# A change to a kernel

A Trainium2 kernel in raw Bass. Each change is traced through the code before it is run; then its result is given, and at the end why.

## The inputs

From the reference program:

~~~python
D_MODEL = 1024
BATCH = 1
SEQ = 1024
DEPTH = 2
DEC_BATCH = 8
DEC_SEQ = 16
PAST_LEN = 256
CHUNK = 64
META = 16
N_HEADS = 16
HEAD_DIM = 64
N_KV_A = 2
WINDOW = 128
WIN_CHUNKS = WINDOW // CHUNK
N_KV_B = 1
N_IDX_HEADS = 8
IDX_DIM = 64
TOPK_MAX = 256
Q_BLOCK = 128
D_FF = 2816
CONV_W = 3
NUM_BUCKETS = 32
MAX_DISTANCE = 128
EPS = 1e-6
N_A = (DEPTH + 1) // 2
N_B = DEPTH // 2
QKV_A = (N_HEADS + 2 * N_KV_A) * HEAD_DIM
QKV_B = (N_HEADS + 2 * N_KV_B) * HEAD_DIM
IN_B = QKV_B + N_IDX_HEADS * IDX_DIM + IDX_DIM + N_IDX_HEADS
SPLIT_B = (N_HEADS * HEAD_DIM, (N_HEADS + N_KV_B) * HEAD_DIM, QKV_B,
           QKV_B + N_IDX_HEADS * IDX_DIM, QKV_B + N_IDX_HEADS * IDX_DIM + IDX_DIM)
kernel_name = "hybrid_swa_sink_dsa_convffn_stream_step"
_drawn_inputs = setup_inputs
def setup_inputs(seed: int = 0) -> dict:
    key = jax.random.key(seed)
    ks = jax.random.split(key, 32)
    f32 = jnp.float32
    nbuf = min(WINDOW, PAST_LEN)
    def nrm(k, shape, scale=1.0):
        return jax.random.normal(k, shape, f32) * scale
    return {
        "x_prompt": nrm(ks[0], (BATCH, SEQ, D_MODEL)),
        "x_sample": nrm(ks[1], (DEC_BATCH, DEC_SEQ, D_MODEL)),
        "cache_meta_k_a": nrm(ks[2], (N_A, DEC_BATCH, META, N_KV_A, HEAD_DIM)),
        "cache_meta_v_a": nrm(ks[3], (N_A, DEC_BATCH, META, N_KV_A, HEAD_DIM)),
        "cache_win_k_a": nrm(ks[4], (N_A, DEC_BATCH, nbuf, N_KV_A, HEAD_DIM)),
        "cache_win_v_a": nrm(ks[5], (N_A, DEC_BATCH, nbuf, N_KV_A, HEAD_DIM)),
        "cache_meta_k_b": nrm(ks[6], (N_B, DEC_BATCH, META, N_KV_B, HEAD_DIM)),
        "cache_meta_v_b": nrm(ks[7], (N_B, DEC_BATCH, META, N_KV_B, HEAD_DIM)),
        "cache_k_b": nrm(ks[8], (N_B, DEC_BATCH, PAST_LEN, N_KV_B, HEAD_DIM)),
        "cache_v_b": nrm(ks[9], (N_B, DEC_BATCH, PAST_LEN, N_KV_B, HEAD_DIM)),
        "cache_kidx_b": nrm(ks[10], (N_B, DEC_BATCH, PAST_LEN, IDX_DIM)),
        "state_conv": nrm(ks[11], (DEPTH, DEC_BATCH, CONV_W - 1, D_FF)),
        "meta_tokens": nrm(ks[12], (META, D_MODEL)),
        "rpe_table": nrm(ks[13], (NUM_BUCKETS, N_HEADS), 0.5),
        "g_attn": 1.0 + nrm(ks[14], (DEPTH, D_MODEL), 0.01),
        "g_ffn": 1.0 + nrm(ks[15], (DEPTH, D_MODEL), 0.01),
        "g_final": 1.0 + nrm(ks[16], (D_MODEL,), 0.01),
        "w_qkv_a": nrm(ks[17], (N_A, D_MODEL, QKV_A), D_MODEL ** -0.5),
        "sinks_a": nrm(ks[18], (N_A, N_HEADS), 0.5),
        "w_o_a": nrm(ks[19], (N_A, N_HEADS * HEAD_DIM, D_MODEL), (N_HEADS * HEAD_DIM) ** -0.5),
        "w_in_b": nrm(ks[20], (N_B, D_MODEL, IN_B), D_MODEL ** -0.5),
        "w_o_b": nrm(ks[21], (N_B, N_HEADS * HEAD_DIM, D_MODEL), (N_HEADS * HEAD_DIM) ** -0.5),
        "w_gate": nrm(ks[22], (DEPTH, D_MODEL, D_FF), D_MODEL ** -0.5),
        "w_up": nrm(ks[23], (DEPTH, D_MODEL, D_FF), D_MODEL ** -0.5),
        "conv_w": nrm(ks[24], (DEPTH, CONV_W, D_FF), CONV_W ** -0.5),
        "conv_b": nrm(ks[25], (DEPTH, D_FF), 0.01),
        "w_down": nrm(ks[26], (DEPTH, D_FF, D_MODEL), D_FF ** -0.5),
    }
def setup_inputs(seed=0):
    import zlib
    import numpy as np
    out = dict(_drawn_inputs(seed))
    spreads = {}
    factors = {'g_attn': 2.943, 'g_ffn': 2.876, 'g_final': 5.714, 'sinks_a': 7.798, 'conv_b': 3.336}
    for name, (base, spread) in spreads.items():
        noise = np.random.default_rng([zlib.crc32(name.encode()), seed]).standard_normal(out[name].shape)
        drawn = base * np.exp(spread * noise) if base else spread * noise
        out[name] = __import__('jax').numpy.asarray(drawn.astype(out[name].dtype))
    for name, factor in factors.items():
        out[name] = (out[name] * factor).astype(out[name].dtype)
    return out
~~~

## The kernel

This version passes the check below. Parts that the changes do not touch are left out, as marked.

~~~python
from contextlib import ExitStack
import numpy as np
import concourse.bass as bass
from concourse import mybir
F32 = mybir.dt.float32
F32R = mybir.dt.float32r
I32 = mybir.dt.int32
I16 = mybir.dt.int16
U16 = mybir.dt.uint16
BF16 = mybir.dt.bfloat16
ALU = mybir.AluOpType
ACT = mybir.ActivationFunctionType
P = 128
D_MODEL = 1024
SEQ = 1024
META = 16
DEC_BATCH = 8
DEC_SEQ = 16
# ... lines 19 to 22 left out
HD = 64
# ... lines 24 to 28 left out
CONV_W = 3
# ... lines 30 to 32 left out
BIG = 1e30
KT = D_MODEL // P
FT = D_FF // P
SAMPLE = DEC_BATCH * DEC_SEQ
MAIN = META + SEQ
# ... lines 38 to 45 stand in the diff
FLEN = 384
SUB = DEC_BATCH * (2 + DEC_SEQ)
CW = META + BAND
# ... lines 49 to 79 left out
def build(nc, a, out):
    with ExitStack() as ctx:
# ... lines 82 to 124 left out
        R = rreg["rms_scale"]
# ... lines 126 to 130 left out
        hreg = region(
# ... lines 132 to 158 left out
        XH, XL = x12["xh"], x12["xl"]
        first = XL[:, :, META + 512:META + 512 + 288].bitcast(F32)
        x3 = region(
# ... lines 162 to 172 left out
        q, OH = x3["q"], x3["oh"]
        x4 = region(
            4 * (3 * T + 1024) + 96,
            [("ga", [P, GA], F32), ("ac", [P, GA], F32), ("gb", [P, T], F32)],
            [("sq0", [P, T], F32), ("sq1", [P, T], F32), ("acc", [P, T], F32)],
            [("skip_t0", [P, T], F32), ("skip_t1", [P, T], F32), ("skip_t2", [P, T], F32), ("brow", [HEADS, FLEN], F32)],
            [("kt0", [P, T], F32), ("kt1", [P, T], F32), ("vf", [P, T], F32),
# ... lines 180 to 187 left out
        def psum(name, shape, at=None):
# ... lines 189 to 193 left out
        with ExitStack() as st:
            ps = [psum(f"ps_gemm{i}", [P, NCH, 512], st) for i in range(2)]
# ... lines 196 to 208 left out
        evac = [sem("gemm_out0"), sem("gemm_out1")]
# ... lines 210 to 240 left out
        for kind, c0, n in proj_a:
# ... lines 242 to 245 left out
        C_FFA = len(chunks)
        C_PB = C_FFA + 3 * FT
        C_WOB = C_PB + len(proj_b)
        C_FFB = C_WOB + KT
        chunk_src = dict(enumerate(chunks))
        for i, (kind, c0, n) in enumerate(proj_b):
# ... lines 252 to 256 left out
        J_FFA = J_WOA + KT
        J_PB = J_FFA + 12 * (FT // 2)
        J_WOB = J_PB + len(proj_b)
# ... lines 260 to 282 left out
            return jb + (0, 8, 8, 9, 10, 11)[k]
        def cols(t):
# ... lines 285 to 294 stand in the diff
        G_END_A = G_KV_A + 4
# ... lines 296 to 303 left out
        G_FIN = G_CTX_B + 6
# ... lines 305 to 335 left out
        def plan_groups(layer, j0, v0):
            at, load, j, v = [], {"dve": 0.0, "act": 0.0}, j0, v0
# ... lines 338 to 363 left out
        AT = (AT_A, AT_B)
# ... lines 365 to 471 left out
        def score_counts():
            got, count = [[], []], 0
            for layer in range(2):
                for i in range(NU):
                    t = UNITS[i]["t"]
                    two = layer and t is not None and 3 <= t < 6
# ... lines 478 to 482 left out
        ki_dup = sem("index_keys_both_halves")
# ... lines 484 to 501 left out
        p_scaled = sem("projections_scaled")
        masks = sem("masks_done")
        kb_dup = sem("k_b_both_halves")
# ... lines 505 to 518 left out
        def final_bank(n):
            ja, jb = (J_FIN - 2) % 2, (J_FIN - 1) % 2
            ga, gb = (G_FIN + 7) % 2, (G_FIN + 8) % 2
# ... lines 522 to 527 left out
        kdup = sem("k_both_halves")
# ... lines 529 to 568 left out
        def wait_at(eng, s, value, per, i):
            if i is None:
                eng.wait_ge(s, value)
            else:
                eng.wait_ge(s, value + per * i)
# ... lines 574 to 580 stand in the diff
                ac = x4["ac"]
                act.activation(ac[:, 0:GA - 2], ac[:, 0:GA - 2], ACT.Gelu_apprx_tanh).then_inc(gel_done, 1)
                wait_at(act, evac[ju % 2], ju // 2 + 1, 6, i)
                if jd is not None:
                    wait_at(act, mm_done, jd, 12, i)
                copy(x3["gu_hi"][:, u, :], x4["gb"][:]).then_inc(guh_done, 1)
            F0 = l * FT
            for u in range(2):
                tile(F0 + u, u, None, j0 + 1 + 2 * u, j0)
            with act.Fori(0, FT // 2 - 2) as i:
                for u in range(2):
                    tile(F0 + 2 + u, u, i, j0 + 4 + 9 + 2 * u, j0 + 4 + 9)
            jb = j0 + 4 + 12 * (FT // 2 - 2)
            for u in range(2):
                tile(F0 + FT - 2 + u, u, None, jb + 9 + 2 * u, jb + 9)
        def ffn_dve(dve, l, j0):
# ... lines 597 to 605 stand in the diff
                return slice(f, f + 1) if i is None else bass.ds(f, 1)
            def gate_take(F, u, j, i):
                cc = convc[u]
# ... lines 609 to 620 stand in the diff
                dve.tensor_copy(gs[:, :, 0:2], cc[:, 0:16].rearrange("p (b w) -> p b w", b=DEC_BATCH)).then_inc(cc_done, 1)
                wait_at(dve, evac[j % 2], j // 2 + 1, 6, i)
                wait_at(dve, cc_done, 2 * F + 2, 4, i)
                dve.tensor_copy(cs[:, fs, 0:2], ga[:, MAIN:MAIN + 2].unsqueeze(1))
                dve.tensor_copy(cs[:, fs, 2:18].rearrange("p a (b w) -> p (a b) w", w=2), gs[:, :, DEC_SEQ:])
                dve.tensor_scalar(x4["ac"][:, 0:GA - 2], ga[:, 0:GA - 2], cc[:, 16:17], cc[:, 19:20],
                                  ALU.mult, ALU.add).then_inc(conv_step, 1)
            def tap_next(F, u, w, i):
                cc, ac = convc[u], x4["ac"][:, 0:GA - 2]
                wait_at(dve, conv_step, 3 * F + w, 6, i)
                dve.scalar_tensor_tensor(ac, ga[:, w:w + GA - 2], cc[:, 16 + w:17 + w], ac, ALU.mult, ALU.add).then_inc(conv_step, 1)
            def gate(F, u, j, i):
                gate_take(F, u, j, i)
                tap_first(F, u, j, i)
# ... lines 635 to 641 stand in the diff
                dve.tensor_tensor(ac[:, 0:MAIN], ac[:, 0:MAIN], R[:, 0:MAIN], ALU.mult)
                dve.tensor_tensor(acs, acs, Rs, ALU.mult).then_inc(ac_scaled, 1)
# ... lines 644 to 653 stand in the diff
                                  ALU.subtract).then_inc(gul_done, 1)
            if x0:
                dve.memset(gb[:, 0:x0], 0.0).then_inc(pad_ga, 1)
            dve.memset(ga[:, 0:2 + x0], 0.0).then_inc(pad_ga, 1)
            dve.memset(gb[:, T - 2:T], 0.0).then_inc(pad_ga, 1)
            dve.wait_ge(pad_ga, 3 * l + 2)
            gate(F0, 0, j0, None)
            up(F0, 0, j0 + 1, None)
            gate(F0 + 1, 1, j0 + 2, None)
            up(F0 + 1, 1, j0 + 3, None)
            jb = j0 + 4
            g_ctx = G_CTX_B if l else G_CTX_A
            def take_ctx(gi0):
                for gi in (gi0, gi0 + 1):
# ... lines 668 to 670 left out
                    dve.tensor_copy(x3["ctx_rows"][:, 4 * gi * P:4 * gi * P + n], tb[g % 2][0:18, 0:n]).then_inc(tr_out[g % 2], 1)
# ... lines 672 to 764 left out
        def _(sp):
# ... lines 766 to 773 left out
            def load_ffn(l, c0):
                gate, up = a["w_gate"][l], a["w_up"][l]
# ... lines 776 to 800 left out
            sp.dma_start(x3["grow"][0:2], a["g_attn"]).then_inc(gains_in, 16)
            sp.dma_start(x3["grow"][2:4], a["g_ffn"]).then_inc(gains_in, 16)
            sp.dma_start(x3["grow"][4:5], a["g_final"].rearrange("(a d) -> a d", a=1)).then_inc(gains_in, 16)
# ... lines 804 to 809 left out
            for l in range(2):
                sp.dma_start(x3["crow"][0:16, l, :], a["state_conv"][l].rearrange("b w f -> (b w) f")).then_inc(const_in, 16)
                sp.dma_start(x3["crow"][16:19, l, :], a["conv_w"][l]).then_inc(const_in, 16)
                sp.dma_start(x3["crow"][19:20, l, :], a["conv_b"][l:l + 1]).then_inc(const_in, 16)
            sp.dma_start(x3["tab"][:], a["rpe_table"]).then_inc(const_in, 16)
            sp.dma_start(x3["bsel"][:], a["c_bucket"]).then_inc(const_in, 16)
# ... lines 816 to 819 left out
            for g in range(KV_A):
                for p in range(2):
                    for h2 in range(4):
                        hd = 8 * g + 2 * h2 + p
                        r = slice(64 * g + 16 * h2, 64 * g + 16 * h2 + 16)
# ... lines 825 to 829 left out
            sp.wait_ge(tr_out[1], 12)
# ... lines 831 to 838 stand in the diff
            S = P * FLEN
            def stream_bias_a(g, p):
                for h2 in range(4):
                    hd = 8 * g + 2 * h2 + p
                    r = slice(64 * g + 16 * h2, 64 * g + 16 * h2 + 16)
# ... lines 844 to 905 left out
            for par in range(2):
                sp.wait_ge(evac[par], (J_PB - par + 1) // 2)
# ... lines 908 to 912 left out
            sp.wait_ge(mm_done, J_PB)
            sp.dma_start(x3["to_stream"][:], a["c_to_stream"]).then_inc(tos_in, 16)
# ... lines 915 to 920 left out
                load_ki(b)
# ... lines 922 to 928 stand in the diff
            kitok = hreg["kitok"]
# ... lines 930 to 933 left out
            for p in range(2):
                for h2 in range(IDX_HEADS // 2):
                    r0 = 64 * p + 16 * h2
                    sp.dma_start(x3["wi_rows"][r0:r0 + 16, :], bass.AP(
                        tensor=wi_dram.tensor, offset=2 * h2 + p, ap=[[IDX_HEADS, 16], [16 * IDX_HEADS, DEC_BATCH]]),
                        allow_slow_non_contiguous=True).then_inc(wi_in, 16)
            for c in range(C_PB + 5, C_PB + 8):
# ... lines 941 to 948 left out
                            tensor=bias_dram.tensor, offset=(2 * h2 + p) * S + o, ap=[[FLEN - 1, 16], [1, n]])).then_inc(sbb_in, 16)
# ... lines 950 to 956 stand in the diff
            for kv, (ip, im, isam) in enumerate(((6, 9, 14), (7, 10, 15))):
                d = slice(HD * kv, HD * (kv + 1))
# ... lines 959 to 961 left out
            def load_stream(b):
                if b >= 1:
                    sp.wait_ge(p_tr, KEY_GROUP[1][STREAM_AT[b - 1]]["j"] + 1)
                for dst, src in ((hreg["sb_kc"][:], a["cache_meta_k_b"][0, b, :, 0]),
                                 (hreg["sb_k"][:], a["cache_k_b"][0, b, :, 0].rearrange("(a p) d -> p a d", p=P))):
# ... lines 967 to 971 left out
                for h2 in range(8):
                    sp.dma_start(hreg["mask_s"][16 * h2:16 * h2 + 16, :],
                                 hreg["sc_s"][16 * b:16 * b + 16, 0:272]).then_inc(mask_in, 16)
# ... lines 975 to 983 left out
            sp.wait_ge(mm_done, J_WOB)
# ... lines 985 to 993 left out
            for c in range(C_WOB + 3, C_FFB):
                if c == C_WOB + 5:
                    sp.wait_ge(p_mul, 2 * NU)
                    for m in range(KT):
                        sp.dma_start(h[:, m, :], park_dram[:, m * T:(m + 1) * T]).then_inc(back[m], 16)
# ... lines 999 to 1012 left out
        def _(pool):
# ... lines 1014 to 1024 left out
            def add_one(m, k):
# ... lines 1026 to 1028 left out
                pool.tensor_tensor(x4["acc"][:], x4["acc"][:], x4["sq0"][:], ALU.add).then_inc(acc_done, 1)
# ... lines 1030 to 1050 left out
            def split_output(layer, i):
# ... lines 1052 to 1060 left out
                pool.tensor_copy(dst(OH), o).then_inc(p_ohi, 1)
                pool.wait_ge(p_ohi, m + 1)
                pool.tensor_tensor(dst(XL), o, dst(OH).bitcast(F32), ALU.subtract).then_inc(p_out, 1)
# ... lines 1064 to 1082 left out
            def add_stream_masks(i):
# ... lines 1084 to 1086 left out
                if b >= 0:
                    pool.wait_ge(mask_in, 16 * 8 * (b + 1))
                    pool.wait_ge(p_red, RED[1][STREAM_AT[b - 1]]["end"])
                    pool.tensor_tensor(rreg["comb_s"][:, :, 0:272], x4["sbias_b"][:, :, 0:272],
                                       hreg["mask_s"][:].unsqueeze(1).to_broadcast([P, 2, 272]), ALU.add).then_inc(p_comb, 1)
                else:
                    pool.tensor_copy(rreg["comb_s"][:, :, 256:272], x4["sbias_b"][:, :, 256:272]).then_inc(p_comb, 1)
            def add_masks(i):
# ... lines 1095 to 1099 left out
                two = x12["bb"][:, 2 * pr:2 * pr + 2, :]
                if i >= 2:
                    pool.wait_ge(p_red, RED[1][i - 2]["end"])
# ... lines 1103 to 1113 left out
                pool.tensor_tensor(dst, bias, mask.unsqueeze(1).to_broadcast([P, 2, mask.shape[1]]), ALU.add).then_inc(p_comb, 1)
# ... lines 1115 to 1119 left out
            for par in range(2):
                pool.wait_ge(evac[par], (J_WOA - par + 1) // 2)
# ... lines 1122 to 1130 left out
            split_ffn(C_FFA, 1)
            def scale_rows(i):
# ... lines 1133 to 1139 stand in the diff
                pool.wait_ge(xl_done, low_count(2, KT - 1))
                pool.wait_ge(ix_sum, DEC_BATCH)
                m01 = hreg["m01"]
                pool.memset(m01[:], 0.0).then_inc(masks, 1)
                for c in range(6):
                    pool.memset(hreg["scm"][:, sc_off[c + 2]:sc_off[c + 2] + META], 0.0).then_inc(masks, 1)
# ... lines 1146 to 1149 left out
                pool.memset(hreg["sb_vc"][0:96, :], 0.0).then_inc(sv_zero, 1)
            for i, (kind, c0, n) in enumerate(proj_b):
# ... lines 1152 to 1154 left out
                if i == 4:
                    pool.wait_ge(tos_in, 16)
                    pool.wait_ge(wi_in, 16 * IDX_HEADS)
                    pool.tensor_tensor(x3["to_stream"][:], x3["to_stream"][:],
                                       x3["wi_rows"][:].unsqueeze(2).to_broadcast([P, DEC_BATCH, P]), ALU.mult).then_inc(tos_scaled, 1)
# ... lines 1160 to 1167 left out
            pool.wait_ge(p_scaled, 1 + KT)
# ... lines 1169 to 1173 left out
            pool.wait_ge(kb_dup, 16)
            for r in range(2):
                pool.tensor_copy(rreg["kbd"][HD * r:HD * (r + 1), META * r:META * (r + 1)],
                                 x4["kt2"][HD * r:HD * (r + 1), 0:META]).then_inc(kbd_done, 1)
# ... lines 1178 to 1198 left out
        @block.tensor
        def _(pe):
# ... lines 1201 to 1231 stand in the diff
                            mm.then_inc(xl_read, 1)
                mm.then_inc(mm_done, 1)
            def square_sum(m, g):
# ... lines 1235 to 1237 left out
                for i in range(NCH):
                    if i == 2:
                        pe.wait_ge(ss_out, 3 * m - 2)
                    pe.matmul(tb[i % 2][:, 0:CH], mean_w[:], x4["acc"][:, i * CH:(i + 1) * CH],
# ... lines 1242 to 1252 stand in the diff
                    pe.wait_ge(evac[j % 2], j // 2 + 6 * i)
                    pe.nop(nofuse=True)
# ... lines 1255 to 1262 stand in the diff
                    pe.wait_ge(w_split, c + 2 + 6 * i)
                    pe.nop(nofuse=True)
                    pe.wait_ge(gul_done, f_done + 2 * i)
                    pe.nop(nofuse=True)
                    for m_ in range(KT):
                        pe.wait_ge(evac[(j + m_) % 2], (j + m_) // 2 + 6 * i)
                        pe.nop(nofuse=True)
# ... lines 1270 to 1277 stand in the diff
                with pe.Fori(0, FT // 2 - 2) as i:
                    job(c0 + 4, jb, i, 0)
# ... lines 1280 to 1290 left out
                job(c + 4, jl + 10, 0, 0)
                job(c + 5, jl + 11, 0, 0)
# ... lines 1293 to 1305 stand in the diff
                pe.wait_ge(gul_done, f_done - 1)
                for m_ in range(2):
                    pe.wait_ge(evac[(j + m_) % 2], (j + m_) // 2)
                    products(m_, 0)
                pe.wait_ge(w_split, c + 2)
                pe.wait_ge(gul_done, f_done)
                for m_ in range(KT):
                    if m_ >= 2:
                        pe.wait_ge(evac[(j + m_) % 2], (j + m_) // 2)
                        if l and m_ >= 5:
# ... lines 1316 to 1319 left out
                    products(m_, 1).then_inc(mm_done, 1)
# ... lines 1321 to 1341 left out
            def prompt(layer, lead, scores, keys, values, meta_values):
# ... lines 1343 to 1406 left out
                for n in range(NU + LAG):
# ... lines 1408 to 1411 left out
                    gs = AT[layer][n]
                    if gs and gs[0]["keys"] is not None:
                        keys(gs[0])
                        gs = gs[1:]
# ... lines 1416 to 1471 left out
            pe.wait_ge(kdup, 32)
            j = J_PA + 1
            pe.wait_ge(evac[j % 2], j // 2 + 1)
# ... lines 1475 to 1483 left out
            pe.transpose(tb[g % 2][:, P:2 * P], x4["vf"][:, MAIN:MAIN + SAMPLE], ident[:]).then_inc(pe_tr, 1)
# ... lines 1485 to 1532 left out
            pe.wait_ge(kdup, 32)
            for par in range(2):
                pe.wait_ge(evac[par], (J_WOA - par + 1) // 2)
# ... lines 1536 to 1544 left out
            for m_ in range(KT):
                gemm(C_WOA + m_, J_WOA + m_, OH, XL, frees_low=m_ == KT - 1)
# ... lines 1547 to 1553 stand in the diff
                g = G_KI + par
                tr_free(g)
                for i, tt in enumerate((range(0, 5), range(5, 9))[par]):
                    c = cols(tt) if tt < 8 else slice(MAIN, MAIN + SAMPLE)
                    mm = pe.transpose(tb[g % 2][:, 72 * i:72 * (i + 1)], x4["kit"][0:72, c], ident[0:72, 0:72])
                mm.then_inc(pe_tr, 1)
            def cached(b):
                g = G_KIS + b
                pe.wait_ge(ki_in[b], 32)
                tr_free(g)
# ... lines 1564 to 1570 stand in the diff
                    pe.wait_ge(ix_relu, 2 * (m - 1))
                for p in range(2):
                    r = slice(HD * p, HD * (p + 1))
                    mm = pe.matmul(ix_bank(m, p)[:, 0:x["c1"] - x["c0"]], hreg[f"qi{x['i'] % 2}"][r, cols(x["t"])],
                                   (x4["kit2"] if p else x4["kit"])[r, META + x["c0"]:META + x["c1"]], start=True, stop=True)
                mm.then_inc(ix_raw, 1)
            def mixed(j):
                m0, m1 = ((0, MIX), (MIX, MIXED))[j - J_MIX]
                def some(k):
                    if k == 0:
                        pe.wait_ge(evac[(j - 1) % 2], (j - 1) // 2 + 1)
                        if j == J_MIX:
                            pe.wait_ge(ki_dup, 16)
                            for g in (G_KIS + DEC_BATCH - 2, G_KIS + DEC_BATCH - 1):
# ... lines 1585 to 1591 stand in the diff
            pe.wait_ge(ix_relu, 2 * MIXED)
            for par in range(2):
                j = J_MIX + 1 - par
                pe.wait_ge(evac[j % 2], j // 2 + 1)
            def stream_products(b):
# ... lines 1597 to 1599 left out
                for p in range(2):
                    r = slice(64 * p, 64 * p + 64)
# ... lines 1602 to 1623 left out
            pe.wait_ge(p_scaled, 1)
# ... lines 1625 to 1703 left out
            pe.wait_ge(kb_dup, 16)
            pe.wait_ge(p_scaled, 1 + KT)
            for par in range(2):
                pe.wait_ge(evac[par], (J_WOB - par + 1) // 2)
            pe.wait_ge(tr_out[0], (G_END_B + 1) // 2)
            pe.wait_ge(tr_out[1], G_END_B // 2)
            def lead_b():
                pe.wait_ge(w_split, C_WOB + 1)
                pe.wait_ge(cand_new, CAND["low"] + S2 - 2)
                keep_busy(C_WOB % 3, po, 30)
            prompt(1, lead_b, scores_b, keys_b,
                   lambda u, tile: hreg["kvtok"][:, tile, HD:] if u["b"] is None else (hreg["sb_v"][:, tile, :] if tile < 2 else hreg["sb_vc"][:]),
                   lambda g: rreg["vbd"][:, 0, :])
# ... lines 1717 to 1723 stand in the diff
            turn_final(0, 0, 7)
            turn_final(1, 0, 8)
            pe.wait_ge(evac[(J_FIN - 1) % 2], (J_FIN - 1) // 2 + 1)
# ... lines 1727 to 1732 left out
        def take_rows(eng, copy, g):
# ... lines 1734 to 1749 left out
            copy(dst, src).then_inc(tr_out[g % 2], 1)
        def take_pair_probs(eng, copy, layer, g):
            j, bank, w = g["j"], tb[g["j"] % 2], g["w"]
            eng.wait_ge(p_tr, j + 1)
            if g["keys"] is not None:
# ... lines 1755 to 1758 left out
                copy(dst, bank[:, 0:w]).then_inc(p_ev[j % 2], 1)
# ... lines 1760 to 1766 left out
            copy(pt_slot(layer, v)[:, 0:w], bank[:, 0:w]).then_inc(p_ev[j % 2], 1)
        def take_kv_a(eng, copy, g):
# ... lines 1769 to 1771 left out
            if i < 2:
                ins = copy(x12["vtok"][:, 4 * i:4 * i + 4, :], bank[:, :].rearrange("p (k n) -> p k n", k=4))
            elif i == 2:
                copy(x12["vmeta"][:], bank[0:META, 0:P])
                ins = copy(rreg["vsam"][:], bank[:, P:2 * P])
            else:
                copy(x12["ktok"][:, 0:2, :], bank[:, 0:2 * P].rearrange("p (k n) -> p k n", k=2))
                ins = copy(x12["ktok"][0:META, 2, :], bank[0:META, 2 * P:3 * P])
            ins.then_inc(tr_out[g % 2], 1)
        @block.scalar
        def _(act):
            def copy(dst, src, scale=1.0):
                return act.activation(dst, src, ACT.Copy, scale=scale)
            def norm(m, j_prev):
                if m == 1:
                    act.wait_ge(stores, 16 * 22)
                def high_part(k):
                    copy(XH[:, k, :], h[:, k, :], gT[:, k, NORM_G[m]:NORM_G[m] + 1]).then_inc(xh_done, 1)
                for k in range(KT):
                    if m:
                        j = j_prev - KT + k
                        act.wait_ge(evac[j % 2], j // 2 + 1)
# ... lines 1794 to 1850 left out
            for n, tiles in enumerate(X_TILES):
                act.wait_ge(x_spread, n + 1)
                bank = tb[n % 2]
                if n < 2:
                    c0 = META + 4 * P * n
                    ins = copy(R[:, c0:c0 + 4 * P], bank[:])
                else:
                    copy(R[:, MAIN:MAIN + SAMPLE], bank[:, 0:P])
                    ins = copy(R[:, 0:META], bank[:, P:P + META])
                ins.then_inc(x_scale, 1)
# ... lines 1861 to 1871 left out
            def take_cached(b):
                g = G_KIS + b
                act.wait_ge(pe_tr, g + 1)
                copy(x3["kit_s"][:, b, :], tb[g % 2][:, 0:PAST]).then_inc(tr_out[g % 2], 1)
# ... lines 1876 to 1882 left out
            def relu_stream(b):
# ... lines 1884 to 1886 left out
                act.activation(x3["rl_s"][:, b % 4, :], stream_bank(b)[:, 0:272], ACT.Relu).then_inc(ix_srelu, 1)
# ... lines 1888 to 1903 left out
            def take_projection(i):
                i, part = i
                j = J_PB + i
# ... lines 1907 to 1913 stand in the diff
                act.wait_ge(pe_tr, g + 1)
                k = 4 * (g - G_KV_B)
                m = min(4, 10 - k)
                copy(hreg["kvtok"][:, k:k + m, :], tb[1][:, 0:P * m].rearrange("p (k n) -> p k n", k=m)).then_inc(tr_out[g % 2], 1)
# ... lines 1918 to 1959 left out
        def _(dve):
            def copy(dst, src):
                return dve.tensor_copy(dst, src)
# ... lines 1963 to 1967 left out
            def add_square(m, k):
                if k and (k % 2 == 0 or (m in (1, 3) and k == KT - 1)):
# ... lines 1970 to 1972 left out
                    dve.tensor_tensor(x4["acc"][:], x4["acc"][:], x4["sq1" if k % 2 == 0 else "sq0"][:], ALU.add).then_inc(acc_done, 1)
# ... lines 1974 to 2043 left out
            dve.memset(h[:, :, T - 2:T], 0.0).then_inc(dve_setup, 1)
            dve.memset(eps[:], EPS).then_inc(dve_setup, 1)
            dve.memset(x_r, 1.0).then_inc(dve_setup, 1)
            dve.memset(R[:, T - 2:T], 1.0).then_inc(dve_setup, 1)
# ... lines 2048 to 2060 left out
            for i, (kind, c0, _) in enumerate(proj_a):
                j = J_PA + i
# ... lines 2063 to 2074 stand in the diff
                dve.wait_ge(evac[par], (J_WOA - par + 1) // 2)
            dve.memset(rreg["vbd"][:], 0.0).then_inc(vbd_zero, 1)
            for g in range(G_KV_A, G_END_A):
                if g % 2 == 0:
                    take_kv_a(dve, copy, g)
# ... lines 2080 to 2082 left out
            dve.memset(OH[:, :, T - 2:T].bitcast(F32), 0.0).then_inc(pad_done, 1)
# ... lines 2084 to 2097 left out
            def reduce_a(i, r):
# ... lines 2099 to 2109 left out
                dve.tensor_tensor_reduce(x_of(0, i)[:, a:b], far[r][:, o:o + w], bias, 1.0, sink, ALU.add, ALU.min,
                                         stat(0, i, r)).then_inc(p_red, 1)
            prompt(0, lambda i, r: None, reduce_a, mask_window)
            add_and_norm(1, J_WOA)
            ffn_dve(dve, 0, J_FFA)
# ... lines 2115 to 2133 stand in the diff
                g = G_KI + par
                dve.wait_ge(pe_tr, g + 1)
# ... lines 2136 to 2140 left out
            def add_scores(n):
# ... lines 2142 to 2149 left out
                else:
                    dve.wait_ge(ix_acc, n if p else n - 2 * (QT - 2) + 2)
                    dve.scalar_tensor_tensor(dst, src, w, dst, ALU.mult, ALU.add).then_inc(ix_acc, 1)
# ... lines 2153 to 2163 left out
            dve.tensor_copy(hreg["sc_s"][:, 0:272], near[:, 0:272]).then_inc(sc_done, 1)
# ... lines 2165 to 2170 left out
            def done(ins):
                ins.then_inc(srch, 1)
# ... lines 2173 to 2190 left out
            for c in range(6):
                ins = dve.memset(inadm[c], -BIG)
# ... lines 2193 to 2205 left out
            def flip(fill):
                for c in range(7):
                    x = search_cols(c)
                    ins = dve.tensor_scalar(x, x, sign[:, c:c + 1], None, ALU.mult)
                done(ins)
                for c in range(6):
                    ins = dve.memset(inadm[c], fill)
# ... lines 2213 to 2227 left out
            for c in range(7):
                ins = dve.scalar_tensor_tensor(low_kept(c), high_half(c), high[:, c:c + 1], low_half(c), ALU.is_equal, ALU.mult)
# ... lines 2230 to 2267 left out
            def reduce_far_b(i, r):
                t = UNITS[i]["t"]
                F = far_keys(t)
# ... lines 2271 to 2275 left out
                x0 = 0 if r == 0 else width_b(t) + CW
# ... lines 2277 to 2279 left out
            def reduce_near_b(i, r):
# ... lines 2281 to 2296 left out
                x0 = far_keys(t) if r == 0 else w
                if t == 7:
# ... lines 2299 to 2303 left out
                    x0, c0, nw = x_w, c_w, BAND
# ... lines 2305 to 2362 left out
~~~

## The check

Each version is built for the chip and then run in the instruction-level simulator with its race detector on. The run must end, and the outputs must be finite and agree with the reference within bounds. A version can fail by a data race, a semaphore race, a deadlock, NaN or inf, wrong values, a read of memory that it has not written, or a refusal by the build. The simulator fills memory that was never written with NaN and refuses most reads of bytes that still belong to an earlier tile.

## Change 1, to the kernel above

~~~diff
--- before.py
+++ after.py
@@ -38,8 +38,13 @@
 T = MAIN + SAMPLE + 2
 NCH = 3
 CH = T // NCH
-X0 = (0, 12)
-CHL = tuple((T - x) // NCH for x in X0)
+END = MAIN + SAMPLE
+X0 = (0, META - (CONV_W - 1))
+EDGES = (400, 912, END)
+COL0 = 512 - EDGES[0]
+HI_AT, LAST = 1024, END - EDGES[1]
+QI_X0, QI_AT = META + 2 * P, 64
+QI_EDGES = (QI_X0 + 448, END)
 QT = SEQ // P
 GA = 2 + MAIN + DEC_BATCH * (2 + DEC_SEQ)
 BAND = 2 * P
@@ -285,10 +290,15 @@
             return slice(META + P * t, META + P * (t + 1))
         def scols(b):
             return slice(MAIN + DEC_SEQ * b, MAIN + DEC_SEQ * (b + 1))
+        def flat(j):
+            return ps[j % 2][:].rearrange("p m n -> p (m n)")
         def pse(j, l=0):
-            return ps[j % 2][:, :, 0:CHL[l]]
-        def c3(ap, l=0):
-            return ap[:, X0[l]:T].rearrange("p (c n) -> p c n", c=NCH)
+            return flat(j)[:, COL0 + X0[l]:COL0 + END]
+        def live(ap, l=0):
+            return ap[:, X0[l]:END]
+        def chunks_of(lay):
+            x0, edges, at = (QI_X0, QI_EDGES, QI_AT - QI_X0) if lay == "qi" else (X0[lay], EDGES, COL0)
+            return [(slice(at + a, at + b), slice(a, b)) for a, b in zip((x0,) + edges[:-1], edges)]
         G_X = 21
         G_LOAD = G_X + 3
         G_KV_A = G_LOAD
@@ -574,7 +584,7 @@
                 eng.nop(nofuse=True)
         def residual(dve, l, j, m, i=None):
             wait_at(dve, mm_done, j + 1, 12, i)
-            dve.tensor_tensor(c3(h[:, m, :], l), c3(h[:, m, :], l), pse(j, l), ALU.add).then_inc(evac[j % 2], 1)
+            dve.tensor_tensor(live(h[:, m, :], l), live(h[:, m, :], l), pse(j, l), ALU.add).then_inc(evac[j % 2], 1)
         def ffn_act(act, copy, l, j0):
             def tile(F, u, i, ju, jd):
                 wait_at(act, conv_step, 3 * F + 3, 6, i)
@@ -597,9 +607,8 @@
             F0 = l * FT
             ga, gb = x4["ga"], x4["gb"]
             gs = ga[:, 2 + MAIN:GA].rearrange("p (b w) -> p b w", b=DEC_BATCH)
-            x0, ch = X0[l], CHL[l]
-            two, end = slice(x0, x0 + 2 * ch), MAIN - x0 - 2 * ch
-            Rm = R[:, x0 + 2 * ch:MAIN]
+            x0 = X0[l]
+            main, sample = slice(COL0 + x0, COL0 + MAIN), slice(COL0 + MAIN, COL0 + END)
             Rs = R[:, MAIN:MAIN + SAMPLE].rearrange("p (b t) -> p b t", b=DEC_BATCH)
             def at_f(F, i):
                 f = F - F0 if i is None else 2 * i + (F - F0)
@@ -609,12 +618,10 @@
                 wait_at(dve, conv_step, 3 * F, 6, i)
                 dve.tensor_copy(cc[:], convT[:, l, at_f(F, i), :].rearrange("p a n -> p (a n)")).then_inc(cc_done, 1)
                 wait_at(dve, mm_done, j + 1, 12, i)
-                src = ps[j % 2]
-                dve.tensor_tensor(ga[:, 2 + x0:2 + x0 + 2 * ch].rearrange("p (c n) -> p c n", c=2), src[:, 0:2, 0:ch],
-                                  R[:, two].rearrange("p (c n) -> p c n", c=2), ALU.mult)
-                dve.tensor_tensor(ga[:, 2 + x0 + 2 * ch:2 + MAIN], src[:, 2, 0:end], Rm, ALU.mult)
-                dve.tensor_tensor(gs[:, :, 2:], src[:, 2, end:end + SAMPLE]
-                                  .rearrange("p (b t) -> p b t", b=DEC_BATCH), Rs, ALU.mult).then_inc(evac[j % 2], 1)
+                src = flat(j)
+                dve.tensor_tensor(ga[:, 2 + x0:2 + MAIN], src[:, main], R[:, x0:MAIN], ALU.mult)
+                dve.tensor_tensor(gs[:, :, 2:], src[:, sample].rearrange("p (b t) -> p b t", b=DEC_BATCH), Rs,
+                                  ALU.mult).then_inc(evac[j % 2], 1)
             def tap_first(F, u, j, i):
                 cc, fs = convc[u], at_f(F, i)
                 wait_at(dve, cc_done, 2 * F + 1, 4, i)
@@ -635,7 +642,7 @@
                 tap_next(F, u, 1, i)
                 tap_next(F, u, 2, i)
             def up(F, u, j, i):
-                ac, src = x4["ac"], ps[j % 2]
+                ac, src = x4["ac"], flat(j)
                 acs = ac[:, 2 + MAIN:GA].rearrange("p (b w) -> p b w", b=DEC_BATCH)[:, :, 0:DEC_SEQ]
                 gv = gb[:, MAIN:MAIN + SAMPLE].rearrange("p (b t) -> p b t", b=DEC_BATCH)
                 wait_at(dve, gel_done, F + 1, 2, i)
@@ -644,10 +651,8 @@
                 wait_at(dve, gul_done, F, 2, i)
                 wait_at(dve, ac_scaled, F + 1, 2, i)
                 wait_at(dve, mm_done, j + 1, 12, i)
-                dve.tensor_tensor(gb[:, two].rearrange("p (c n) -> p c n", c=2), src[:, 0:2, 0:ch],
-                                  ac[:, two].rearrange("p (c n) -> p c n", c=2), ALU.mult)
-                dve.tensor_tensor(gb[:, x0 + 2 * ch:MAIN], src[:, 2, 0:end], ac[:, x0 + 2 * ch:MAIN], ALU.mult)
-                dve.tensor_tensor(gv, src[:, 2, end:end + SAMPLE].rearrange("p (b t) -> p b t", b=DEC_BATCH),
+                dve.tensor_tensor(gb[:, x0:MAIN], src[:, main], ac[:, x0:MAIN], ALU.mult)
+                dve.tensor_tensor(gv, src[:, sample].rearrange("p (b t) -> p b t", b=DEC_BATCH),
                                   acs, ALU.mult).then_inc(evac[j % 2], 1)
                 wait_at(dve, guh_done, F + 1, 2, i)
                 dve.tensor_tensor(x3["gu_lo"][:, u, :], gb[:], x3["gu_hi"][:, u, :].bitcast(F32),
@@ -831,8 +836,8 @@
             sp.dma_start(bias_dram.rearrange("h p f -> h p f"), x4["brow"][:].unsqueeze(1).to_broadcast([HEADS, P, FLEN])).then_inc(bias_out, 16)
             j = J_PA
             sp.wait_ge(evac[j % 2], j // 2 + 1)
-            sp.dma_start(x4["kt0"][64:128, :], x4["kt0"][0:64, :]).then_inc(kdup, 16)
-            sp.dma_start(x4["kt1"][0:64, :], x4["kt1"][64:128, :]).then_inc(kdup, 16)
+            sp.dma_start(x4["kt0"][64:128, 0:END], x4["kt0"][0:64, 0:END]).then_inc(kdup, 16)
+            sp.dma_start(x4["kt1"][0:64, 0:END], x4["kt1"][64:128, 0:END]).then_inc(kdup, 16)
             for c in range(C_WOA, C_WOA + 3):
                 load_w(c)
             sp.wait_ge(bias_out, 16)
@@ -922,7 +927,7 @@
             for c in range(C_PB + 3, C_PB + 5):
                 load_w(c)
             sp.wait_ge(evac[J_PB % 2], J_PB // 2 + 1)
-            sp.dma_start(x4["kit2"][64:128, :], x4["kit"][0:64, :]).then_inc(ki_dup, 16)
+            sp.dma_start(x4["kit2"][64:128, 0:END], x4["kit"][0:64, 0:END]).then_inc(ki_dup, 16)
             for par in range(2):
                 g = G_KI + par
                 sp.wait_ge(tr_out[g % 2], g // 2 + 1)
@@ -950,7 +955,7 @@
             for c in range(C_PB + 8, C_PB + 12):
                 load_w(c)
             sp.wait_ge(pe_tr, G_KV_B + 3)
-            sp.dma_start(x4["kt2"][64:128, :], x4["kt2"][0:64, :]).then_inc(kb_dup, 16)
+            sp.dma_start(x4["kt2"][64:128, 0:END], x4["kt2"][0:64, 0:END]).then_inc(kb_dup, 16)
             for g in range(G_KV_B + 1, G_KV_B + 3):
                 sp.wait_ge(tr_out[g % 2], g // 2 + 1)
             kvtok = hreg["kvtok"]
@@ -1133,7 +1138,7 @@
                 j = J_PB + i
                 pool.wait_ge(evac[j % 2], j // 2 + 1)
                 dst = x4["kt2"][:] if i == 5 else q[:, i - 6, :]
-                pool.tensor_tensor(dst, dst, R[:], ALU.mult).then_inc(p_scaled, 1)
+                pool.tensor_tensor(live(dst), live(dst), live(R), ALU.mult).then_inc(p_scaled, 1)
             def set_masks_b():
                 pool.wait_ge(parked, 16)
                 pool.wait_ge(sq_done, 16)
@@ -1201,31 +1206,29 @@
             def tr_free(g):
                 if g >= 2:
                     pe.wait_ge(tr_out[g % 2], g // 2)
-            def gemm(c, j, x_hi, x_lo, n=P, gate=None, between=None, l=0, frees_low=False):
+            def gemm(c, j, x_hi, x_lo, n=P, gate=None, between=None, lay=0, frees_low=False):
                 pe.wait_ge(w_split, c + 1)
                 if j >= 2:
                     pe.wait_ge(evac[j % 2], j // 2)
                 wh, wl = whi[c % 3], wlo[c % 3]
-                x0, ch = X0[l], CHL[l]
+                f = flat(j)
                 if gate is not None:
                     for k in range(KT):
                         pe.wait_ge(xh_done, gate + k + 1)
                         for w in (wh, wl):
-                            for m in range(NCH):
-                                pe.matmul(ps[j % 2][0:n, m, 0:ch], w[:, k, 0:n], x_hi[:, k, x0 + m * ch:x0 + (m + 1) * ch],
-                                          start=(k == 0 and w is wh), stop=False)
+                            for o, t in chunks_of(lay):
+                                pe.matmul(f[0:n, o], w[:, k, 0:n], x_hi[:, k, t], start=(k == 0 and w is wh), stop=False)
                     for k in range(KT):
                         pe.wait_ge(xl_done, low_count(gate // KT, k))
-                        for m in range(NCH):
-                            mm = pe.matmul(ps[j % 2][0:n, m, 0:ch], wh[:, k, 0:n], x_lo[:, k, x0 + m * ch:x0 + (m + 1) * ch],
-                                           start=False, stop=(k == KT - 1))
+                        for o, t in chunks_of(lay):
+                            mm = pe.matmul(f[0:n, o], wh[:, k, 0:n], x_lo[:, k, t], start=False, stop=(k == KT - 1))
                     mm.then_inc(mm_done, 1)
                     return
                 for k in range(KT):
                     for w, x in ((wh, x_hi), (wh, x_lo), (wl, x_hi)):
-                        for m in range(NCH):
-                            mm = pe.matmul(ps[j % 2][0:n, m, 0:ch], w[:, k, 0:n], x[:, k, x0 + m * ch:x0 + (m + 1) * ch],
-                                           start=(k == 0 and w is wh and x is x_hi), stop=(k == KT - 1 and w is wl))
+                        for o, t in chunks_of(lay):
+                            mm = pe.matmul(f[0:n, o], w[:, k, 0:n], x[:, k, t], start=(k == 0 and w is wh and x is x_hi),
+                                           stop=(k == KT - 1 and w is wl))
                         if between is not None and x is x_lo:
                             between(k)
                         if frees_low and x is x_lo:
@@ -1242,11 +1245,10 @@
                               start=True, stop=True).then_inc(ss_done, 1)
             def ffn(c0, j0, m, gu0, g_ctx):
                 guh, gul = x3["gu_hi"], x3["gu_lo"]
-                x0, ch = X0[m // 2], CHL[m // 2]
-                gemm(c0, j0, XH, XL, gate=8 * m, l=m // 2)
+                gemm(c0, j0, XH, XL, gate=8 * m, lay=m // 2)
                 square_sum(m, G_END_A if m == 1 else G_END_B)
                 for k in range(1, 4):
-                    gemm(c0 + k, j0 + k, XH, XL, l=m // 2)
+                    gemm(c0 + k, j0 + k, XH, XL, lay=m // 2)
                 def job(c, j, i, n_it):
                     pe.wait_ge(w_split, c + 1 + 6 * i)
                     pe.nop(nofuse=True)
@@ -1255,8 +1257,8 @@
                     wh, wl = whi[c % 3], wlo[c % 3]
                     for k in range(KT):
                         for w, x in ((wh, XH), (wh, XL), (wl, XH)):
-                            for m_ in range(NCH):
-                                mm = pe.matmul(ps[j % 2][:, m_, 0:ch], w[:, k, :], x[:, k, x0 + m_ * ch:x0 + (m_ + 1) * ch],
+                            for o, t in chunks_of(m // 2):
+                                mm = pe.matmul(flat(j)[:, o], w[:, k, :], x[:, k, t],
                                                start=(k == 0 and w is wh and x is XH), stop=(k == KT - 1 and w is wl))
                     mm.then_inc(mm_done, 1)
                 def down(c, j, i, f_done):
@@ -1270,8 +1272,8 @@
                         for u in range(2):
                             wh, wl = whi[(c + u) % 3], wlo[(c + u) % 3]
                             for w, x in ((wh, guh), (wh, gul), (wl, guh)):
-                                for i_ in range(NCH):
-                                    mm = pe.matmul(ps[(j + m_) % 2][:, i_, 0:ch], w[:, m_, :], x[:, u, x0 + i_ * ch:x0 + (i_ + 1) * ch],
+                                for o, t in chunks_of(m // 2):
+                                    mm = pe.matmul(flat(j + m_)[:, o], w[:, m_, :], x[:, u, t],
                                                    start=(u == 0 and w is wh and x is guh), stop=(u == 1 and w is wl))
                         mm.then_inc(mm_done, 1)
                 jb = j0 + 4
@@ -1293,13 +1295,12 @@
                 ctx_transposes(m // 2, g_ctx, 4)
                 last_down(m // 2, c + 6, jl + 12, gu0 + FT)
             def last_down(l, c, j, f_done):
-                x0, ch = X0[l], CHL[l]
                 def products(m_, u):
                     wh, wl = whi[(c + u) % 3], wlo[(c + u) % 3]
                     guh, gul = x3["gu_hi"], x3["gu_lo"]
                     for w, x in ((wh, guh), (wh, gul), (wl, guh)):
-                        for i_ in range(NCH):
-                            mm = pe.matmul(ps[(j + m_) % 2][:, i_, 0:ch], w[:, m_, :], x[:, u, x0 + i_ * ch:x0 + (i_ + 1) * ch],
+                        for o, t in chunks_of(l):
+                            mm = pe.matmul(flat(j + m_)[:, o], w[:, m_, :], x[:, u, t],
                                            start=(u == 0 and w is wh and x is guh), stop=(u == 1 and w is wl))
                     return mm
                 pe.wait_ge(w_split, c + 1)
@@ -1547,7 +1548,7 @@
             ffn(C_FFA, J_FFA, 1, 0, G_CTX_A)
             gemm(C_PB, J_PB, XH, XL, HD + IDX_HEADS, gate=16)
             square_sum(2, G_KI)
-            gemm(C_PB + 1, J_PB + 1, XH, XL)
+            gemm(C_PB + 1, J_PB + 1, XH, XL, lay="qi")
             pe.wait_ge(ss_out, 6)
             pe.wait_ge(evac[J_PB % 2], J_PB // 2 + 1)
             for par in range(2):
@@ -1564,7 +1565,7 @@
                 for i in range(2):
                     mm = pe.transpose(tb[g % 2][:, P * i:P * (i + 1)], ki_cached(b)[:, i, :], ident[:])
                 mm.then_inc(pe_tr, 1)
-            gemm(C_PB + 2, J_PB + 2, XH, XL, between=cached)
+            gemm(C_PB + 2, J_PB + 2, XH, XL, between=cached, lay="qi")
             def index_chunk(m):
                 x = IXC[m]
                 if m >= 2:
@@ -1585,7 +1586,7 @@
                                 pe.wait_ge(tr_out[g % 2], g // 2 + 1)
                     for m in range(m0 + k * (m1 - m0) // KT, m0 + (k + 1) * (m1 - m0) // KT):
                         index_chunk(m)
-                gemm(C_PB + j - J_PB, j, XH, XL, between=some)
+                gemm(C_PB + j - J_PB, j, XH, XL, between=some, lay="qi")
             mixed(J_MIX)
             pe.wait_ge(ix_relu, 2 * MIX)
             mixed(J_MIX + 1)
@@ -1717,7 +1718,7 @@
             pe.wait_ge(pad_done, 2)
             pe.wait_ge(p_out, 2 * NU)
             for m_ in range(KT):
-                gemm(C_WOB + m_, J_WOB + m_, OH, XL, l=1, frees_low=m_ == KT - 1)
+                gemm(C_WOB + m_, J_WOB + m_, OH, XL, lay=1, frees_low=m_ == KT - 1)
             ffn(C_FFB, J_FFB, 3, FT, G_CTX_B)
             turn_first(6)
             pe.wait_ge(evac[(J_FIN - 2) % 2], (J_FIN - 2) // 2 + 1)
@@ -1907,7 +1908,8 @@
                 act.wait_ge(mm_done, j + 1)
                 dst = x4["kt2"][:] if i == 5 else q[:, i - 6, :]
                 for p in part:
-                    ins = copy(dst[:, p * CH:(p + 1) * CH], ps[j % 2][:, p, 0:CH], 1.0 if i == 5 else -HD ** -0.5)
+                    a, b = p * CH, min((p + 1) * CH, END)
+                    ins = copy(dst[:, a:b], flat(j)[:, COL0 + a:COL0 + b], 1.0 if i == 5 else -HD ** -0.5)
                 if 2 in part:
                     ins.then_inc(evac[j % 2], 1)
             def take_kv_b(g):
@@ -2063,12 +2065,12 @@
                 dve.wait_ge(mm_done, j + 1)
                 src = pse(j)
                 if kind == "k":
-                    dve.tensor_tensor(c3(x4["kt0"][0:64, :]), src[0:64], c3(R[0:64, :]), ALU.mult)
-                    ins = dve.tensor_tensor(c3(x4["kt1"][64:128, :]), src[64:128], c3(R[64:128, :]), ALU.mult)
+                    dve.tensor_tensor(live(x4["kt0"][0:64, :]), src[0:64], live(R[0:64, :]), ALU.mult)
+                    ins = dve.tensor_tensor(live(x4["kt1"][64:128, :]), src[64:128], live(R[64:128, :]), ALU.mult)
                 elif kind == "v":
-                    ins = dve.tensor_tensor(c3(x4["vf"][:]), src, c3(R[:]), ALU.mult)
+                    ins = dve.tensor_tensor(live(x4["vf"][:]), src, live(R[:]), ALU.mult)
                 else:
-                    ins = dve.scalar_tensor_tensor(c3(q[:, c0 // P, :]), src, -HD ** -0.5, c3(R[:]), ALU.mult, ALU.mult)
+                    ins = dve.scalar_tensor_tensor(live(q[:, c0 // P, :]), src, -HD ** -0.5, live(R[:]), ALU.mult, ALU.mult)
                 ins.then_inc(evac[j % 2], 1)
             dve.wait_ge(mm_done, J_WOA)
             for par in range(2):
@@ -2115,19 +2117,20 @@
             add_and_norm(2, J_PB - KT)
             dve.wait_ge(sq_done, 16)
             dve.wait_ge(mm_done, J_PB + 1)
-            dve.tensor_tensor(c3(x4["kit"][0:72, :]), pse(J_PB)[0:72], c3(R[0:72, :]), ALU.mult).then_inc(evac[J_PB % 2], 1)
+            dve.tensor_tensor(live(x4["kit"][0:72, :]), pse(J_PB)[0:72], live(R[0:72, :]), ALU.mult).then_inc(evac[J_PB % 2], 1)
             dve.wait_ge(parked, 16)
             dve.wait_ge(ctx_out, 32)
             def take_qi(i):
                 j = J_PB + 1 + i
                 dve.wait_ge(mm_done, j + 1)
-                dst, src = hreg[f"qi{i % 2}"], ps[j % 2]
+                dst, src = hreg[f"qi{i % 2}"], flat(j)
                 if i >= 2:
                     dve.wait_ge(ix_raw, MIX * (i - 1))
-                o = MAIN - 2 * CH
-                dve.tensor_tensor(x3["qis"][:, :, i, :], src[:, 2, o:o + SAMPLE].rearrange("p (b t) -> p b t", b=DEC_BATCH),
-                                  R[:, MAIN:MAIN + SAMPLE].rearrange("p (b t) -> p b t", b=DEC_BATCH), ALU.mult)
-                dve.tensor_tensor(c3(dst[:]), pse(j), c3(R[:]), ALU.mult).then_inc(evac[j % 2], 1)
+                o = QI_AT + MAIN - QI_X0
+                dve.tensor_tensor(x3["qis"][:, :, i, :], src[:, o:o + SAMPLE].rearrange("p (b t) -> p b t", b=DEC_BATCH),
+                                  R[:, MAIN:END].rearrange("p (b t) -> p b t", b=DEC_BATCH), ALU.mult)
+                dve.tensor_tensor(dst[:, QI_X0:END], src[:, QI_AT:QI_AT + END - QI_X0], R[:, QI_X0:END],
+                                  ALU.mult).then_inc(evac[j % 2], 1)
             take_qi(0)
             kitok = hreg["kitok"]
             for par in range(2):
~~~

### Trace

1. The hunks, in order.
   - Constants: `X0` goes from (0, 12) to (0, 14). `CHL` goes. `END`=1168, `EDGES`=(400, 912, 1168), `COL0`=112, `QI_X0`=272, `QI_AT`=64 and `QI_EDGES`=(720, 1168) arrive. `HI_AT` and `LAST` have no printed use.
   - Helpers: `c3` goes; `flat`, a new `pse`, `live` and `chunks_of` arrive.
   - `residual`: adds `live(h)` and a flat PSUM span.
   - `ffn_dve`: `gate_take` and `up` use the slices `main` and `sample`, one multiply fewer each.
   - SP: the four duplicating DMAs (kt0, kt1, kit, kt2) stop at column `END`.
   - Pool: `scale_rows` multiplies live columns only.
   - PE: `gemm`, `job`, `down` and `products` iterate `chunks_of`. The index-query gemms use `lay="qi"`, and the output gemms of layer 1 use `lay=1`.
   - ACT: `take_projection` copies from flat columns.
   - DVE: the k, v, q, kit and `take_qi` evacuations change.

2. Chunk arithmetic. MAIN=1040, T=1170, END=1168. Layout 0 gives PSUM 112:512 for tokens 0:400, 512:1024 for 400:912, and 1024:1280 for 912:1168. Layout 1 starts at 126:512 for tokens 14:400. The "qi" offset is 64-272=-208, giving 64:512 for 272:720 and 512:960 for 720:1168. Does a matmul cross a bank? Every piece lies inside one multiple of 512 fp32 words and none exceeds 512 columns, which meets the one-bank rule in the Trainium skill's PSUM page. The tile is `[P, NCH, 512]`, so merging its two free dimensions is a plain contiguous view.

3. Accumulation flags. `start=(k == 0 and w is wh ...)` holds once per chunk, and each chunk owns its bank. No two pieces of one gemm share a bank, and `between` work already ran beside full three-bank gemms, so its output was outside those banks. With `n`=72, `f[0:n, o]` covers the rows that `pse(J_PB)[0:72]` reads. This holds.

4. Unwritten PSUM reads. `pse(j, l)` is 112+x0 to 1280, exactly the union of the pieces of layout l. `gate_take` reads `main` = 112+x0:1152 and `sample` = 1152:1280. Token 1040 maps to 112+1040=1152, so the split falls in the right place. Widths: 1040-x0 against `ga[:, 2+x0:2+MAIN]`, also 1040-x0; 128 as 8 by 16 against `gs[:, :, 2:]`.

5. FFN tiles. Is `ga` fully written for the taps over 0:GA-2? `dve.memset(ga[:, 0:2 + x0], 0.0)` covers 0:16 for layer 1, the multiply covers 16:1042, and `gs` gets states plus samples. Is `gb` fully written before ACT copies `x4["gb"][:]`? 0:14 by memset, 14:1040, 1040:1168, and 1168:1170 by memset. The `pad_ga` wait of 3l+2 is 2, then 5, matching two and three increments. No gap.

6. Is 14 early enough? Conv output at token t reads `ga` columns t to t+2, which are tokens t-2 to t. The first prompt token is 16, needing 14 and 15. For tokens 14 and 15 the layer 1 output gemm (`lay=1`) and its residual must both run; the range is a subset of the old one from 12. Columns 12 and 13 of `h` keep an older finite value, and no output token's conv reaches them. The conv state comes from tokens MAIN-2 and MAIN-1.

7. Matching layouts. Which layout does the evacuation assume? FFN gemms use `m // 2`, thus 0 and 1, and `last_down(m // 2, ...)` agrees with `residual` on l. The call sites inside `add_and_norm` are left out; they passed l before, when layouts also had to agree. The first FFN gemm of layer 1 has `gate=8 * m` and `lay=m // 2` =1, matched by `x0` in `ffn_dve`.

8. The "qi" layout. Gemms for J_PB+1, J_PB+2 and both `mixed` jobs use it, and these are the four index-query chunks (512 columns / 128). `take_qi` reads `o`=64+1040-272=832 to 960 for samples; chunk two maps token 1040 to 832. The main multiply reads 64:960 into `dst[:, 272:1168]`, 896 wide on all three operands. The two pieces fill 64:960 exactly, so the unused third bank is never read.

9. Does anyone read query columns below 272? `index_chunk` reads `cols(x["t"])`, with `cols(t)` starting at 16+128t, so t must be at least 2. `IXC` is left out, but the score side has six tiles: `sc_off[c + 2]` for c in range(6), and `n - 2 * (QT - 2) + 2` in the accumulation. Tiles 0 and 1 have no more than TOPK_MAX=256 ordinary keys, so no selection is due there. This is the riskiest new bound, and the printed lines support it.

10. The two pad columns. Could 1168:1170 reach a reader unwritten? `h` pads are set by `dve.memset(h[:, :, T - 2:T], 0.0)`, never touched by `residual`, and carried through `park_dram` at T width. R pads are memset too, and because the `h` pads are, full-width square sums and splits stay finite. For kt0, kt1, kit and kt2, the duplicating DMAs and Pool now also stop at 1168, so the missing pad writes have no printed full-width reader. In `index_chunk` the keys reach META+c1, at most MAIN; transposes stop at MAIN+SAMPLE.

11. ACT copies. p=0: 0:390 from 112:502. p=1: 390:780 from 502:892. p=2: 780:1168 from 892:1280. Does a copy over a bank edge race? All run after `mm_done` reaches j+1, by which point every piece is done, and `evac` rises only with part 2. PE rewrites those banks only after `evac`. The local names `a, b` shadow the argument only inside this function, which uses no input from it.

12. Ordering on DVE. The removed multiplies carried no increment; `evac` stays on the last sample multiply. `wait_at(dve, evac[j % 2], ...)` still precedes the tap read of `ga`, and ACT's wait on `evac` still precedes its copy of `gb`. No semaphore total changes: `mm_done` and `xl_read` keep their increments at the same place, the last matmul of the chunk loop, and `evac` keeps its own on the last instruction of each evacuation.

13. Operand legality. Each DVE multiply has one PSUM input; `src[64:128]`, kt1 and R share a start partition. Pool's operands are SBUF. Reads over several banks are allowed on trn2 by the Trainium skill's advanced page. No allocation grows.

14. Remaining exposure: a hidden use of `c3`, `CHL` or the old per-bank layout would break it, yet no printed line shows one. The forecast is that the version runs clean. The riskiest new access is the partial `qi` tile, closed by the six-tile indexing from tile 2; second is layer 1 starting at 14, closed by the two-token reach of the conv.

Verdict before the run: it passes the check (chance of passing: 88 in 100).

### Result

The version passed the check. It also gave the right result on a Trainium2 chip.

## Why change 1 passed

A near version read memory that it had not written, or went out of bounds:

~~~text
RuntimeError: Attempt to read data for sbuf tensor kt0 (id: 113) accessed memory that's partially uninitialized
~~~

From that version to this one:

~~~diff
--- before.py
+++ after.py
@@ -43,4 +43,5 @@
 EDGES = (400, 912, END)
 COL0 = 512 - EDGES[0]
+HI_AT, LAST = 1024, END - EDGES[1]
 QI_X0, QI_AT = META + 2 * P, 64
 QI_EDGES = (QI_X0 + 448, END)
@@ -836,6 +837,6 @@
             j = J_PA
             sp.wait_ge(evac[j % 2], j // 2 + 1)
-            sp.dma_start(x4["kt0"][64:128, :], x4["kt0"][0:64, :]).then_inc(kdup, 16)
-            sp.dma_start(x4["kt1"][0:64, :], x4["kt1"][64:128, :]).then_inc(kdup, 16)
+            sp.dma_start(x4["kt0"][64:128, 0:END], x4["kt0"][0:64, 0:END]).then_inc(kdup, 16)
+            sp.dma_start(x4["kt1"][0:64, 0:END], x4["kt1"][64:128, 0:END]).then_inc(kdup, 16)
             for c in range(C_WOA, C_WOA + 3):
                 load_w(c)
@@ -927,5 +928,5 @@
                 load_w(c)
             sp.wait_ge(evac[J_PB % 2], J_PB // 2 + 1)
-            sp.dma_start(x4["kit2"][64:128, :], x4["kit"][0:64, :]).then_inc(ki_dup, 16)
+            sp.dma_start(x4["kit2"][64:128, 0:END], x4["kit"][0:64, 0:END]).then_inc(ki_dup, 16)
             for par in range(2):
                 g = G_KI + par
@@ -955,5 +956,5 @@
                 load_w(c)
             sp.wait_ge(pe_tr, G_KV_B + 3)
-            sp.dma_start(x4["kt2"][64:128, :], x4["kt2"][0:64, :]).then_inc(kb_dup, 16)
+            sp.dma_start(x4["kt2"][64:128, 0:END], x4["kt2"][0:64, 0:END]).then_inc(kb_dup, 16)
             for g in range(G_KV_B + 1, G_KV_B + 3):
                 sp.wait_ge(tr_out[g % 2], g // 2 + 1)
~~~

The change narrows the evacuations that went through `c3` to the columns that the matmuls write. `live(ap)` ends at `END`, 1168, while the tiles `kt0`, `kt1` and `kit` are `T`, 1170, columns wide. The old `c3` ended at `T`, so the evacuation itself used to fill columns 1168 and 1169. After the change no printed line writes them in those tiles.

The place where this could most easily have broken is the set of DMAs that duplicate keys to the other 64 partitions. `sp.dma_start(x4["kt0"][64:128, 0:END], x4["kt0"][0:64, 0:END])` reads only what `live(x4["kt0"][0:64, :])` wrote.

The near version kept `x4["kt0"][0:64, :]` as the source and so read two unwritten columns. Its message names `kt0` and calls the memory "partially uninitialized", which fits a span whose first 1168 columns are written and whose last two are not. The `kt1`, `kit` and `kt2` lines differ in the same way; the run stopped at `kt0`, so whether each of those would fail is not run. The rule, that a read of unwritten bytes is refused, comes from the check and the message. `HI_AT, LAST` has no printed use.

In PSUM the same match holds: `pse(j, l)` spans exactly the union of the `chunks_of` pieces.

The trace in hindsight. The forecast was right. Step 10 decided it: it asked whether columns 1168:1170 reach a reader unwritten and closed that on the duplicating DMAs stopping at 1168. It treated the matter briefly, and step 14 ranked the partial `qi` tile and the start at 14 as riskier, although the near version failed on the pad columns.

Step 7 rested on the left-out calls inside `add_and_norm`, and step 9 partly on the left-out `IXC`; for this version's inputs the pass settles both doubts. It also settles the doubt in step 14 about a hidden use of `c3` or `CHL`.

The recounted numbers hold: 112:1280 for layout 0, 126 as the layer 1 start, 64:960 for "qi", 832 for the samples.

To carry over. When a change narrows the columns that an evacuation writes, check every later whole-width read of that tile, DMA copies between partitions included, against the new last written column. Check too that each PSUM read span lies inside the union of the matmul pieces.
